# A change to a kernel

A Trainium2 kernel in Tile for eight cores. Each change is traced through the code before it is run; then its result is given, and at the end why.

## The inputs

From the reference program:

~~~python
D_MODEL = 1024
BATCH = 1
SEQ = 256
DEPTH = 2
CHUNK = 64
Q_BLOCK = 128
ATTN_HEADS = 4
ATTN_WIDTH = D_MODEL // 2
ATTN_HEAD_DIM = ATTN_WIDTH // (2 * ATTN_HEADS)
POOL_WINDOWS = (2, 4, 8, 16)
POOL_GROUPS = len(POOL_WINDOWS)
POOL_WIDTH = D_MODEL // 4
POOL_GROUP_DIM = POOL_WIDTH // POOL_GROUPS
LRU_WIDTH = D_MODEL // 4
LRU_BLOCKS = 4
LRU_BLOCK_DIM = LRU_WIDTH // LRU_BLOCKS
LRU_C = 8.0
CONV_WIDTH = 4
MIX_WIDTH = ATTN_WIDTH + POOL_WIDTH + LRU_WIDTH
IN_WIDTH = 3 * ATTN_WIDTH + POOL_WIDTH + 2 * LRU_WIDTH
IN_SPLITS = (ATTN_WIDTH, 2 * ATTN_WIDTH, 3 * ATTN_WIDTH,
             3 * ATTN_WIDTH + POOL_WIDTH, 3 * ATTN_WIDTH + POOL_WIDTH + LRU_WIDTH)
D_FF = ((8 * D_MODEL // 3 + 127) // 128) * 128
N_EXPERTS = 8
TOP_K = 2
MOE_BLOCK = 256
LN_EPS = 1e-5
HEAD_NORM_EPS = 1e-5
kernel_name = 'hybrid_diffattn_pool_rglru_moe_deepnorm'
~~~

The reference program's inputs, by name, type and shape, before any split over the cores:

~~~text
x: bfloat16 [1, 256, 1024]
w_in: bfloat16 [2, 1024, 2304]
w_out: bfloat16 [2, 1024, 1024]
attn_lambda: bfloat16 [2, 4, 64]
attn_subln_g: bfloat16 [2, 128]
pool_w: bfloat16 [2, 4, 64, 64]
pool_scale: bfloat16 [2, 256]
conv_w: bfloat16 [2, 4, 256]
conv_b: bfloat16 [2, 256]
lru_wa: bfloat16 [2, 4, 64, 64]
lru_ba: bfloat16 [2, 256]
lru_wi: bfloat16 [2, 4, 64, 64]
lru_bi: bfloat16 [2, 256]
lru_lambda: bfloat16 [2, 256]
ln1_g: bfloat16 [2, 1024]
ln1_b: bfloat16 [2, 1024]
ln2_g: bfloat16 [2, 1024]
ln2_b: bfloat16 [2, 1024]
ffn_w_gate: bfloat16 [1, 1024, 2816]
ffn_w_up: bfloat16 [1, 1024, 2816]
ffn_w_down: bfloat16 [1, 2816, 1024]
router_w: bfloat16 [1, 1024, 8]
moe_w_gate: bfloat16 [1, 8, 1024, 2816]
moe_w_up: bfloat16 [1, 8, 1024, 2816]
moe_w_down: bfloat16 [1, 8, 2816, 1024]
~~~

## The kernel

This version passes the check below. Parts that the changes do not touch are left out, as marked.

~~~python
import math
import concourse.tile as tile
import concourse.bass as bass
from concourse import mybir
A8 = ("core_a", "core_b", "hbm")
BF = mybir.dt.bfloat16
F32 = mybir.dt.float32
I32 = mybir.dt.int32
ACT = mybir.ActivationFunctionType
ALU = mybir.AluOpType
AX = mybir.AxisListType
GROUPS = [list(range(8))]
ALPHA = 4.0 ** 0.25
CAP = 128
LN_EPS = 1e-5
NEG = -1.0e30
def input_shard_spec():
    return {
        "w_out": (None, None, A8),
        "ffn_w_gate": (None, None, A8),
        "ffn_w_up": (None, None, A8),
        "ffn_w_down": (None, A8, None),
        "moe_w_gate": (None, A8, None, None),
        "moe_w_up": (None, A8, None, None),
        "moe_w_down": (None, A8, None, None),
    }
def kernel(tc, ins, outs):
# ... lines 28 to 32 left out
    grp = pid % 4
    def bcast(ap, n, axis=1):
        return ap
    import contextlib
    es = contextlib.ExitStack()
    with es:
        cst = es.enter_context(tc.sbuf_pool(name="cst", bufs=1))
        wp = es.enter_context(tc.sbuf_pool(name="wts", bufs=1))
        act = es.enter_context(tc.sbuf_pool(name="act", bufs=1))
        tmp = es.enter_context(tc.sbuf_pool(name="tmp", bufs=3))
        ps = es.enter_context(tc.psum_pool(name="ps", bufs=7))
        pw = es.enter_context(tc.psum_pool(name="pw", bufs=1))
        wbank = pw.tile([128, 512], F32, name="wbank")
        def bank(dt=F32, shape=None):
            t = ps.tile([128, 512] if dt == F32 else [128, 1024], dt, name="bank", tag="bank")
            return t
        s.preload_act_table_set("natural_log_exp_and_others")
        x_tok = act.tile([128, 2, 1024], BF, name="x_tok", tag="tok")
# ... lines 51 to 58 left out
        def after(d, *insts):
            for i_ in insts:
                tc.add_manual_dep(d.ins, i_.ins.name, mybir.DependencyInfo(mybir.DependencyClass.Sync, mybir.DependencyReason.DATA), reason="order of the loads")
            return d
        def load_w_in(l, *first):
            w_in_t.append(wp.tile([128, 8, 3, 128], BF, name=f"w_in{l}", tag="w_in", bufs=1))
            src = ins["w_in"][l].rearrange("(k p) c -> p k c", p=128)
            for j in range(3):
                off = c_s + a_s * (bases[j] - heads[j] - 256) + heads[j]
                off = nc.snap(off, engines=[mybir.EngineType.SP], min_val=0, max_val=2304 - 128)
                d = after(nc.sync.dma_start(out=w_in_t[l][:, :, j, :], in_=src[:, :, bass.ds(off, 128)]), *first)
            return d
        w_first = load_w_in(0)
        w_out_t = []
        def load_w_out(l, *first):
            w = wp.tile([128, 8, 128], BF, name=f"w_out{l}", tag=f"w_out{l}", bufs=1)
            src = ins["w_out"][l]
            after(nc.sync.dma_start(out=w[:, 0:4, :], in_=src[0:512, :].rearrange("(r p) d -> p r d", p=128)), *first)
            after(nc.sync.dma_start(out=w[0:64, 4:8, :], in_=src[768:1024, :].rearrange("(r p) d -> p r d", p=64)), *first)
            after(nc.sync.dma_start(out=w[64:128, 4:8, :], in_=src[512:768, :].rearrange("(r p) d -> p r d", p=64)), *first)
            w_out_t.append(w)
        prow = cst.tile([128, 128], BF, name="prow")
        v.memset(prow[:], 0.0)
        prow2 = cst.tile([64, 128], BF, name="prow2")
        goff = grp * 64
        lruw = cst.tile([64, 2, 3, 64], BF, name="lruw")
# ... lines 85 to 92 left out
        lam_in = cst.tile([128, 2, 4, 64], BF, name="lam_in")
# ... lines 94 to 97 left out
        fg = wp.tile([128, 8, 352], BF, name="fg", tag="fg")
        fu = wp.tile([128, 8, 352], BF, name="fu", tag="fu")
        fd = wp.tile([128, 3, 1024], BF, name="fd", tag="fd")
        after(nc.sync.dma_start(out=fg[:], in_=ins["ffn_w_gate"][0].rearrange("(k p) f -> p k f", p=128)), w_first)
        after(nc.sync.dma_start(out=fu[:], in_=ins["ffn_w_up"][0].rearrange("(k p) f -> p k f", p=128)), w_first)
        after(nc.sync.dma_start(out=fd[:, 0:2, :], in_=ins["ffn_w_down"][0][0:256].rearrange("(k p) f -> p k f", p=128)), w_first)
        fd_ld = after(nc.sync.dma_start(out=fd[0:96, 2, :], in_=ins["ffn_w_down"][0][256:352]), w_first)
        gb = cst.tile([128, 4, 128], BF, name="gb")
        wr_t = cst.tile([128, 8, 8], BF, name="wr_t")
        def load_late(first):
            for j, n in enumerate(("ln1_g", "ln1_b", "ln2_g", "ln2_b")):
                after(nc.sync.dma_start(out=gb[:, j, :], in_=ins[n][1, bass.ds(pid * 128, 128)].partition_broadcast(128)), first)
            after(nc.sync.dma_start(out=wr_t[:], in_=ins["router_w"][0].rearrange("(k p) e -> p k e", p=128)), first)
        mg = wp.tile([128, 8, 2816], BF, name="mg")
        mu = wp.tile([128, 8, 2816], BF, name="mu")
        md = wp.tile([128, 9, 1024], BF, name="md")
# ... lines 114 to 123 left out
        def stream(n, first):
            for _ in range(n):
                if bulk_i[0] >= len(bulk):
                    return
                o, i_ = bulk[bulk_i[0]]
                bulk_i[0] += 1
                after(nc.sync.dma_start(out=o, in_=i_), first)
        dmat = tmp.tile([128, 2, 256], F32, name="dmat", tag="ex", bufs=2)
        g.iota(dmat[:], pattern=[[-128, 2], [1, 256]], base=0, channel_multiplier=-1, allow_small_or_imprecise_dtypes=True)
        tcnt = tmp.tile([128, 256], F32, name="tcnt", tag="f256", bufs=7)
        g.iota(tcnt[:], pattern=[[1, 256]], base=1, channel_multiplier=0, allow_small_or_imprecise_dtypes=True)
        identf = cst.tile([128, 128], F32, name="identf")
        v.memset(identf[:], 1.0)
        g.affine_select(out=identf[:], in_=identf[:], pattern=[[-1, 128]], base=0, channel_multiplier=1, compare_op=ALU.is_equal, fill=0.0)
        ident = cst.tile([128, 128], BF, name="ident")
        v.tensor_copy(out=ident[:], in_=identf[:])
        onesm = cst.tile([128, 1], BF, name="onesm")
        v.memset(onesm[:], 1.0 / 1024)
        onesf = cst.tile([128, 128], F32, name="onesf")
        v.memset(onesf[:], 1.0)
        ones = cst.tile([128, 128], BF, name="ones")
        v.memset(ones[:], 1.0)
        triu = cst.tile([128, 128], BF, name="triu")
        v.memset(triu[:], 1.0)
        g.affine_select(out=triu[:], in_=triu[:], pattern=[[1, 128]], base=0, channel_multiplier=-1, compare_op=ALU.is_gt, fill=0.0)
        iota_c = cst.tile([128, 128], F32, name="iota_c")
        g.iota(iota_c[:], pattern=[[1, 128]], base=0, channel_multiplier=0, allow_small_or_imprecise_dtypes=True)
        qz = cst.tile([128, 2, 256], BF, name="qz")
        v.memset(qz[:], 0.0)
        mrow = cst.tile([128, 128], BF, name="mrow")
        v.memset(mrow[:], 0.0)
        v.memset(mrow[0:1, 0:64], 1.0)
        nrow = cst.tile([128, 128], BF, name="nrow")
        v.memset(nrow[:], 0.0)
        v.memset(nrow[0:1, 64:128], NEG)
        epsc = cst.tile([128, 1], F32, name="epsc")
        v.memset(epsc[:], 1e-5)
        onec = cst.tile([128, 1], F32, name="onec")
        v.memset(onec[:], 1.0)
        tinyc = cst.tile([128, 1], F32, name="tinyc")
        v.memset(tinyc[:], 1.0e-36)
        zpad = cst.tile([64, 260], BF, name="zpad")
        v.memset(zpad[:, 0:3], 0.0)
        def warm(n, rhs):
            for _ in range(n):
                pe.matmul(wbank[:, 0:256], ones[:], rhs, start=True, stop=True)
        hT = act.tile([128, 8, 256], BF, name="xT", tag="hT", bufs=1)
# ... lines 171 to 187 left out
        wtab = cst.tile([128, 4], F32, name="wtab")
        for i in range(4):
            v.memset(wtab[:, i:i + 1], float(2 << i))
        win = cst.tile([128, 1], F32, name="win")
        v.tensor_copy(out=win[:], in_=wtab[:, bass.ds(grp, 1)])
        g.tensor_scalar(out=tcnt[:], in0=tcnt[:], scalar1=win[:], scalar2=None, op0=ALU.min)
        after(s.activation(out=tcnt[:], in_=tcnt[:], func=ACT.Ln), xt_s)
        s.activation(out=tcnt[:], in_=tcnt[:], func=ACT.Exp, scale=-1.0)
        qmat = cst.tile([128, 2, 256], BF, name="qmat")
        for i in range(2):
            b1 = tmp.tile([128, 256], F32, name="b1", tag="f256", bufs=7)
# ... lines 199 to 205 left out
        par = cst.tile([128, 96], F32, name="par")
        s.copy(out=par[:, 64:84], in_=pps[:, 0:20])
        def P(i, p0=0, p1=128):
            return par[p0:p1, i:i + 1]
        L1G, L1B, L2G, L2B, CW, CB, BA, BI, LAM, PSC, SUB = 0, 16, 32, 48, 64, 72, 74, 76, 78, 80, 82
        lrug = cst.tile([64, 2, 4, 192], BF, name="lrug", tag="lrug", bufs=1)
        cbb = cst.tile([64, 2], BF, name="cbb")
        gbias = cst.tile([128, 2], F32, name="gbias")
        e_ = cst.tile([64, 8], F32, name="e_")
        u_ = cst.tile([64, 8], F32, name="u_")
        lsum = cst.tile([128, 2, 2], F32, name="lsum")
        drv = cst.tile([128, 16], F32, name="drv")
        def lru_params():
# ... lines 219 to 237 left out
            v.tensor_tensor(out=u_[:, 6:8], in0=u_[:, 6:8], in1=u_[:, 4:6], op=ALU.add)
            v.tensor_tensor(out=u_[:, 2:4], in0=u_[:, 2:4], in1=u_[:, 4:6], op=ALU.add)
            v.reciprocal(out=u_[:, 2:4], in_=u_[:, 2:4])
            v.tensor_tensor(out=u_[:, 6:8], in0=u_[:, 6:8], in1=u_[:, 2:4], op=ALU.mult)
            v.tensor_tensor(out=u_[:, 6:8], in0=u_[:, 6:8], in1=e_[:, 2:4], op=ALU.mult)
            v.tensor_scalar(out=e_[:, 0:2], in0=e_[:, 0:2], scalar1=0.0, scalar2=None, op0=ALU.max)
            e_done = v.tensor_tensor(out=e_[:, 0:2], in0=e_[:, 0:2], in1=u_[:, 6:8], op=ALU.add)
            v.tensor_scalar(out=drv[0:64, 0:2], in0=e_[:, 0:2], scalar1=-16.0, scalar2=None, op0=ALU.mult)
            v.tensor_scalar(out=drv[0:64, 2:4], in0=e_[:, 0:2], scalar1=-8.0, scalar2=None, op0=ALU.mult)
            v.tensor_scalar(out=drv[0:64, 4:6], in0=e_[:, 0:2], scalar1=16.0 * math.sqrt(0.5), scalar2=None, op0=ALU.mult)
            v.tensor_scalar(out=drv[64:128, 8:10], in0=par[64:128, PSC:PSC + 2], scalar1=-1.0, scalar2=None, op0=ALU.mult)
        def attn_params(first):
            linit = [0.8 - 0.6 * math.exp(-0.3 * l) for l in range(2)]
            for l in range(2):
                v.tensor_scalar(out=drv[:, 10 + l:11 + l], in0=P(SUB + l), scalar1=1.0 - linit[l], scalar2=None, op0=ALU.mult)
            lpr = tmp.tile([128, 2, 2, 64], F32, name="lpr", tag="f256", bufs=7)
            lv = lam_in[:].rearrange("p l (a b) d -> p l a b d", b=2)
            for l in range(2):
                after(v.tensor_tensor(out=lpr[:, l], in0=lv[:, l, :, 0, :], in1=lv[:, l, :, 1, :], op=ALU.mult), first)
            v.tensor_reduce(out=lsum[:], in_=lpr[:], axis=AX.X, op=ALU.add)
            s.activation(out=lsum[:], in_=lsum[:], func=ACT.Exp)
            for l in range(2):
                v.scalar_tensor_tensor(out=drv[:, 12 + l:13 + l], in0=lsum[:, l, 1:2], scalar=linit[l], in1=lsum[:, l, 0:1], op0=ALU.subtract, op1=ALU.subtract)
        gcol = cst.tile([128, 3, 8, 2], BF, name="gcol")
        aown = cst.tile([128, 8], F32, name="aown")
        def ln_params():
            pps2 = bank(BF)
            pe.transpose(pps2[:, 0:64], prow2[:], ident[0:64, 0:64])
            v.tensor_copy(out=par[:, 0:64], in_=pps2[:, 0:64])
            for n, (gi, bi) in enumerate(((L1G, L1B), (L2G, L2B), (L1G + 8, L1B + 8))):
                v.tensor_scalar(out=gcol[:, n, :, 0], in0=par[:, gi:gi + 8], scalar1=-1.0, scalar2=None, op0=ALU.mult)
                v.tensor_copy(out=gcol[:, n, :, 1], in_=par[:, bi:bi + 8])
            for n, c in enumerate((L1G, L1B, L2G, L2B)):
                v.tensor_scalar(out=aown[:, n:n + 1], in0=par[:, bass.ds(pid + c, 1)], scalar1=ALPHA, scalar2=None, op0=ALU.mult)
            for n, c in enumerate((L1G, L2G)):
                v.tensor_copy(out=aown[:, 4 + n:5 + n], in_=par[:, bass.ds(pid + c, 1)])
        csr = cst.tile([128, 1096], BF, name="csr")
        v.memset(csr[:], 0.0)
        srow = cst.tile([128, 256], BF, name="srow")
        v.memset(srow[:], 0.0)
        def fold(n, w, c0):
            M = w.shape[2]
            p = bank()
            for k in range(8):
                pe.matmul(p[0:2, 0:M], gcol[:, n, k, :], w[:, k, :], start=(k == 0), stop=(k == 7))
            s.copy(out=csr[0:2, c0:c0 + M], in_=p[0:2, 0:M])
        def allgather(out, in_, name):
            with tc.collective(replica_groups=GROUPS, shared_outs=[out], sems=1, stream=name) as cc:
                (r,) = cc.sems
                inc = cc.remote_dma_broadcast_einops(out, in_, remote_sem=r, repeat="R p f -> S p R f")
                cc.wait_inc(r, inc, acquire=[out])
        def alltoall(out, in_, name):
            with tc.collective(replica_groups=GROUPS, shared_outs=[out], sems=1, stream=name) as cc:
                (r,) = cc.sems
                inc = cc.remote_dma_broadcast_einops(out, in_, remote_sem=r, rearrange="R P S F -> S P R F")
                cc.wait_inc(r, inc, acquire=[out])
        def norm_stats(z, name, between):
            sp = bank()
            zsq = tmp.tile([128, 256], BF, name="zsq", tag="sq", bufs=2)
            s.activation(out=zsq[:], in_=z, func=ACT.Square)
            for i in range(2):
                pe.matmul(sp[:, i:i + 1], z[:, 128 * i:128 * i + 128], onesm[:], start=True, stop=True)
                pe.matmul(sp[:, 2 + i:3 + i], zsq[:, 128 * i:128 * i + 128], onesm[:], start=True, stop=True)
            s4 = tmp.tile([128, 4], F32, name="s4l")
            v.tensor_copy(out=s4[:, 0:2], in_=sp[:, 0:2])
            v.tensor_scalar(out=s4[:, 2:4], in0=sp[:, 2:4], scalar1=LN_EPS / 8, scalar2=None, op0=ALU.add)
            sall = act.tile([128, 8, 4], F32, name=f"sall_{name}")
            allgather(sall[:], s4[:], f"s{name}")
            between()
            return sall
        def stat_cols(sall, name):
            st = act.tile([128, 16], F32, name=f"st_{name}")
            v.tensor_reduce(out=st[:, 4:8], in_=sall[:].rearrange("p r c -> p c r"), axis=AX.X, op=ALU.add)
            v.scalar_tensor_tensor(out=st[:, 8:10], in0=st[:, 4:6], scalar=-1.0, in1=st[:, 4:6], op0=ALU.mult, op1=ALU.mult)
            v.tensor_tensor(out=st[:, 10:12], in0=st[:, 6:8], in1=st[:, 8:10], op=ALU.add)
            s.activation(out=st[:, 12:14], in_=st[:, 10:12], func=ACT.Ln)
            s.activation(out=st[:, 6:8], in_=st[:, 12:14], func=ACT.Exp, scale=-0.5)
            return st
        last_exp = [None]
        def table(name, first):
            return after(s.preload_act_table_set(name), first)
        def stat_rows(st, name, mean_too=True):
            cb = tmp.tile([128, 2, 2], BF, name="cb")
# ... lines 321 to 324 left out
            for i in range(2):
                pe.transpose(rp[0:2, 128 * i:128 * i + 128], cb[:, i, :], ident[:])
            v.tensor_copy(out=srow[0:2, :], in_=rp[0:2, 0:256])
            if not mean_too:
                return None
            bp = bank()
            mb = act.tile([128, 512], F32, name=f"mb_{name}", tag="mb", bufs=1)
            for j in (2, 3, 0, 1):
                dg = tmp.tile([128, 128], F32, name="dg", bufs=2)
                v.tensor_scalar(out=dg[:], in0=identf[:], scalar1=st[:, 4 + j:5 + j], scalar2=None, op0=ALU.mult)
                pe.matmul(bp[:, 128 * j:128 * j + 128], onesf[:], dg[:], start=True, stop=True)
                if j == 3:
                    s.copy(out=mb[:, 256:512], in_=bp[:, 256:512])
            s.copy(out=mb[:, 0:256], in_=bp[:, 0:256])
            return mb
        def residual(z, mb, n, name, first=None):
            r = act.tile([128, 256], F32, name=f"res_{name}", tag="res", bufs=1)
            r0 = g.tensor_tensor(out=r[:], in0=z[:], in1=mb[:, 0:256], op=ALU.subtract)
            if first is not None:
                after(r0, first)
            g.tensor_tensor(out=r[:], in0=r[:], in1=mb[:, 256:512], op=ALU.mult)
            g.tensor_scalar(out=r[:], in0=r[:], scalar1=aown[:, 2 * n:2 * n + 1], scalar2=aown[:, 2 * n + 1:2 * n + 2], op0=ALU.mult, op1=ALU.add)
            return r
        def scaled(res, n, name):
            rg = act.tile([128, 256], F32, name=f"rg_{name}", tag="resg", bufs=1)
            g.tensor_scalar(out=rg[:], in0=res, scalar1=aown[:, 4 + n:5 + n], scalar2=None, op0=ALU.mult)
            return rg
        def finish_z(zp, res, rg, n, name):
            z = act.tile([128, 256], BF, name=f"z_{name}", tag="z", bufs=2)
            zx = z
            if n is not None:
                zx = act.tile([128, 256], BF, name=f"zg_{name}", tag="zg", bufs=1)
                v.scalar_tensor_tensor(out=zx[:], in0=zp[:, 0:256], scalar=aown[:, 4 + n:5 + n], in1=rg[:], op0=ALU.mult, op1=ALU.add)
            else:
                v.tensor_tensor(out=z[:], in0=res, in1=zp[:, 0:256], op=ALU.add)
            zall = exchange_z(zx, name)
            if n is not None:
                v.tensor_tensor(out=z[:], in0=res, in1=zp[:, 0:256], op=ALU.add)
            return z, zall
        def exchange_z(z, name):
            zall = act.tile([128, 8, 256], BF, name=f"zall_{name}", tag="zall", bufs=2)
            allgather(zall[:], z[:], name)
            return zall
        def mixing(l, hT, kp, qp, stats=None):
            w = w_in_t[l]
            yT = act.tile([128, 256], BF, name="mix_yT")
            C0 = 704
            if stats is not None:
                st, mb = stats
                rb = mb[:, 256:512]
            def proj_T(dst, j, c0, c1):
                for k in range(8):
                    m = pe.matmul(dst[0:c1 - c0, 0:256], w[:, k, j, c0:c1], hT[:, k, :], start=(k == 0), stop=(k == 7 and stats is None))
                if stats is not None:
                    pe.matmul(dst[0:c1 - c0, 0:256], csr[:, C0 + 128 * j + c0:C0 + 128 * j + c1], srow[:], start=False, stop=True)
            def proj_tok(dst, j, c0, c1):
                n = c1 - c0
                for i in range(2):
                    for k in range(8):
                        pe.matmul(dst[:, n * i:n * i + n], hT[:, k, 128 * i:128 * i + 128], w[:, k, j, c0:c1], start=(k == 0), stop=(k == 7 and stats is None))
                    if stats is not None:
                        pe.matmul(dst[:, n * i:n * i + n], srow[:, 128 * i:128 * i + 128], csr[:, C0 + 128 * j + c0:C0 + 128 * j + c1], start=False, stop=True)
            if stats is not None:
                pe.matmul(kp[:, 0:256], csr[:, C0:C0 + 128], srow[:], start=False, stop=True)
                pe.matmul(qp[:, 0:256], csr[:, C0 + 128:C0 + 256], srow[:], start=False, stop=True)
            with tc.If(pid < 4) as cmp:
                vp = bank()
                kT = act.tile([128, 256], BF, name="mix_kT", tag="mix_kT", bufs=1)
                if stats is None:
                    v.tensor_copy(out=kT[:], in_=kp[:, 0:256])
                else:
                    v.tensor_tensor(out=kT[:], in0=kp[:, 0:256], in1=rb, op=ALU.mult)
                    rq = tmp.tile([128, 4], F32, name="rq")
                    v.tensor_scalar(out=rq[:, 0:2], in0=st[:, 6:8], scalar1=0.125, scalar2=None, op0=ALU.mult)
                    v.tensor_scalar(out=rq[:, 2:4], in0=st[:, 6:8], scalar1=-0.125, scalar2=None, op0=ALU.mult)
                s.copy(out=qz[0:64, 0, :], in_=qp[0:64, 0:256])
                v.tensor_copy(out=qz[64:128, 1, :], in_=qp[64:128, 0:256])
                order = (1, 0)
                sps, mxs, exs, pTs = {}, {}, {}, {}
                for b in order:
# ... lines 405 to 407 left out
                    for m in range(2):
                        pe.matmul(sps[b][:, m, :], qz[:, m, 128 * b:128 * b + 128], kT[:, 0:ke], start=True, stop=False)
                        pe.matmul(sps[b][:, m, ke - 128:ke], mrow[:], nrow[:], start=False, stop=True)
                proj_tok(vp, 2, 0, 128)
                warm(7, kT[:])
                vt = act.tile([128, 2, 128], BF, name="mix_vt", tag="mix_vt", bufs=1)
                for b in order:
                    mx = tmp.tile([128, 8], F32, name="mx")
                    mxs[b] = mx
                    v.tensor_reduce(out=mx[:, 0:2], in_=sps[b], axis=AX.X, op=ALU.max)
                    mxd = v.tensor_scalar(out=mx[:, 2:4], in0=mx[:, 0:2], scalar1=(-0.125 if stats is None else rq[:, 2 + b:3 + b]), scalar2=None, op0=ALU.mult)
                if l == 0:
                    attn_params(mxd)
                for b in order:
                    ke = 128 * (b + 1)
                    mx = mxs[b]
                    ex = tmp.tile([128, 2, 256], BF, name="ex", tag="exb", bufs=2)
# ... lines 425 to 427 left out
                for i in range(2):
                    if stats is None:
                        after(s.copy(out=vt[:, i, :], in_=vp[:, 128 * i:128 * i + 128]), exd)
                    else:
                        after(s.activation(out=vt[:, i, :], in_=vp[:, 128 * i:128 * i + 128], func=ACT.Copy, scale=st[:, 6 + i:7 + i]), exd)
                for b in order:
                    mx = mxs[b]
                    v.reciprocal(out=mx[:, 6:8], in_=mx[:, 4:6])
                    dgs = tmp.tile([128, 2, 128], BF, name="dgs", tag="dgs", bufs=4)
                    v.tensor_scalar(out=dgs[:, 0, :], in0=ident[:], scalar1=mx[:, 6:7], scalar2=None, op0=ALU.mult)
                    v.tensor_scalar(out=dgs[:, 1, :], in0=ident[:], scalar1=mx[:, 7:8], scalar2=drv[:, 12 + l:13 + l], op0=ALU.mult, op1=ALU.mult)
                    tp = bank()
                    for i in range(b + 1):
                        for m in range(2):
                            pe.matmul(tp[:, 128 * i:128 * i + 128], exs[b][:, m, 128 * i:128 * i + 128], dgs[:, m, :], start=(m == 0), stop=(m == 1))
                    pT = tmp.tile([128, 256], BF, name="pT", tag="pT", bufs=2)
                    pTs[b] = pT
                    if b == 1:
                        v.tensor_copy(out=pT[:, 0:256], in_=tp[:, 0:256])
                    else:
                        s.copy(out=pT[:, 0:128], in_=tp[:, 0:128])
                op_ = bank()
                rm = tmp.tile([128, 8], F32, name="rm", tag="mx")
                on = tmp.tile([128, 256], BF, name="on", tag="pd", bufs=2)
                sq = tmp.tile([128, 256], BF, name="sq", tag="sq", bufs=2)
# ... lines 453 to 462 left out
                s.activation(out=rm[:, 4:6], in_=rm[:, 2:4], func=ACT.Exp, scale=-0.5)
                tp = bank()
                for b in range(2):
                    dg2 = tmp.tile([128, 128], BF, name="dg2", bufs=2)
                    v.tensor_scalar(out=dg2[:], in0=ident[:], scalar1=rm[:, 4 + b:5 + b], scalar2=None, op0=ALU.mult)
                    pe.matmul(tp[:, 128 * b:128 * b + 128], on[:, 128 * b:128 * b + 128], dg2[:], start=True, stop=True)
                v.tensor_scalar(out=yT[:], in0=tp[:, 0:256], scalar1=drv[:, 10 + l:11 + l], scalar2=None, op0=ALU.mult)
            with cmp.Else():
                gp = bank()
                f64 = lambda nm: tmp.tile([64, 260], F32, name=nm, tag="f256", bufs=7)
                xpb = zpad
# ... lines 474 to 479 left out
                uT = act.tile([64, 256], BF, name="mix_uT", tag="mix_kT", bufs=1)
                s.copy(out=uT[:], in_=qp[0:64, 0:256])
                rp = bank()
                for j in range(4):
                    pe.matmul(rp[:, 0:256], lrug[:, l, j, 0:128], xpb[:, j:j + 256], start=(j == 0), stop=(j == 3))
                proj_T(gp, 2, 64, 128)
                xcp = bank()
                for j in range(4):
                    pe.matmul(xcp[0:64, 0:256], lrug[:, l, j, 128:192], xpb[:, j:j + 256], start=(j == 0), stop=(j == 3))
                th = act.tile([128, 256], F32, name="mix_th", tag="th")
                v.tensor_scalar(out=th[:], in0=rp[:, 0:256], scalar1=gbias[:, l:l + 1], scalar2=-44.0, op0=ALU.add, op1=ALU.max)
                xg = f64("mix_xg")[:, 0:256]
                if stats is None:
                    s.copy(out=xg[:], in_=gp[0:64, 0:256])
                else:
                    v.tensor_tensor(out=xg[:], in0=gp[0:64, 0:256], in1=rb[0:64, :], op=ALU.mult)
                s.activation(out=th[:], in_=th[:], func=ACT.Exp, scale=-1.0)
                s.activation(out=th[:], in_=th[:], func=ACT.Ln, scale=1.0, bias=onec[:])
                rv = f64("mix_rv")[:, 0:256]
                s.activation(out=rv[:], in_=th[0:64, :], func=ACT.Exp, scale=-1.0)
                a2 = f64("mix_a2")[:, 0:256]
                s.activation(out=a2[:], in_=rv[:], func=ACT.Exp, scale=drv[0:64, l:l + 1])
                hy = f64("mix_hy")[:, 0:256]
                s.activation(out=hy[:], in_=rv[:], func=ACT.Square, scale=drv[0:64, 4 + l:5 + l])
                iv = f64("mix_iv")[:, 0:256]
                s.activation(out=iv[:], in_=th[64:128, :], func=ACT.Exp, scale=-1.0)
                x2 = act.tile([64, 256], F32, name="mix_x2", tag="zg", bufs=1)
                s.activation(out=x2[:], in_=xg[:], func=ACT.Square, scale=math.sqrt(0.044715))
                av = f64("mix_av")[:, 0:256]
                yv = f64("mix_yv")[:, 0:256]
                v.tensor_scalar(out=yv[:], in0=rv[:], scalar1=drv[0:64, l:l + 1], scalar2=None, op0=ALU.mult)
                v.tensor_tensor(out=hy[:], in0=hy[:], in1=yv[:], op=ALU.add)
                v.scalar_tensor_tensor(out=a2[:], in0=a2[:], scalar=-1.0, in1=hy[:], op0=ALU.add, op1=ALU.min)
                v.tensor_tensor(out=a2[:], in0=a2[:], in1=yv[:], op=ALU.max)
                s.activation(out=a2[:], in_=a2[:], func=ACT.Ln, scale=-1.0, bias=tinyc[0:64, :])
                s.activation(out=a2[:], in_=a2[:], func=ACT.Exp, scale=0.5)
                s.activation(out=av[:], in_=rv[:], func=ACT.Exp, scale=drv[0:64, 2 + l:3 + l])
                v.scalar_tensor_tensor(out=x2[:], in0=x2[:], scalar=1.0, in1=xg[:], op0=ALU.add, op1=ALU.mult)
                v.tensor_scalar(out=x2[:], in0=x2[:], scalar1=-27.0, scalar2=None, op0=ALU.max)
                v.scalar_tensor_tensor(out=iv[:], in0=xcp[0:64, 0:256], scalar=P(CB + l, 0, 64), in1=iv[:], op0=ALU.add, op1=ALU.mult)
                v.tensor_tensor(out=a2[:], in0=a2[:], in1=iv[:], op=ALU.mult)
                hh = yv
                v.tensor_tensor_scan(out=hh[:], data0=av[:], data1=a2[:], initial=0.0, op0=ALU.mult, op1=ALU.add)
                s.activation(out=x2[:], in_=x2[:], func=ACT.Exp, scale=-2.0 * math.sqrt(2.0 / math.pi))
                s.activation(out=x2[:], in_=x2[:], func=ACT.Ln, scale=1.0, bias=onec[0:64, :])
# ... lines 525 to 528 left out
                for i in range(2):
                    pe.matmul(up[:, 64 * i:64 * i + 64], uT[:, 128 * i:128 * i + 128], lruw[:, l, 2, :], start=True, stop=True)
                ut = act.tile([128, 2, 64], BF, name="mix_ut", tag="mix_vt", bufs=1)
                for i in range(2):
                    if stats is None:
                        s.copy(out=ut[:, i, :], in_=up[:, 64 * i:64 * i + 64])
                    else:
                        s.activation(out=ut[:, i, :], in_=up[:, 64 * i:64 * i + 64], func=ACT.Copy, scale=st[:, 6 + i:7 + i])
# ... lines 537 to 542 left out
        def out_proj(l, yT, between):
            yall = act.tile([128, 8, 256], BF, name=f"yall{l}", tag="yall", bufs=1)
            allgather(yall[:], yT[:], f"y{l}")
            between()
            zp = bank()
            for r in range(8):
                pe.matmul(zp[:, 0:256], w_out_t[l][:, r, :], yall[:, r, :], start=(r == 0), stop=(r == 7))
            return zp
        xres0 = act.tile([128, 256], F32, name="xres0", tag="res", bufs=1)
# ... lines 552 to 554 left out
        stream(2, fd_ld)
        rg = scaled(xres0[:], 0, "a0")
        zp = out_proj(0, yT, lambda: fold(0, fg[:], 0))
        z, zall = finish_z(zp, xres0[:], rg, 0, "a0")
        fold(0, fu[:], 352)
        sall = norm_stats(z[:], "a0", lambda: warm(4, z[:]))
        FM = (128, 128, 96)
        gps = [bank() for _ in range(3)]
        firsts = []
        for f in range(3):
            M = FM[f]
            for k in range(8):
                firsts.append(pe.matmul(gps[f][0:M, 0:256], fg[:, k, 128 * f:128 * f + M], zall[:, k, :], start=(k == 0), stop=False))
        load_w_in(1, firsts[0])
        load_w_out(1, firsts[0])
        stream(4, firsts[0])
        st = stat_cols(sall, "a0")
        mb = stat_rows(st, "a0")
        rb = mb[:, 256:512]
        for f in range(3):
            M = FM[f]
            pe.matmul(gps[f][0:M, 0:256], csr[:, 128 * f:128 * f + M], srow[:], start=False, stop=True)
        tl = table("silu_and_others", last_exp[0])
        srs = []
        for f in range(3):
            M = FM[f]
            gs = tmp.tile([128, 260], F32, name="gs", tag="f256", bufs=7)[0:M, 0:256]
            v.tensor_tensor(out=gs, in0=gps[f][0:M, 0:256], in1=rb[0:M, :], op=ALU.mult)
            t = tmp.tile([128, 260], F32, name="t", tag="f256", bufs=7)[0:M, 0:256]
            sl = after(s.activation(out=t, in_=gs, func=ACT.Silu), tl)
            gs_last = g.tensor_tensor(out=t, in0=t, in1=rb[0:M, :], op=ALU.mult)
            srs.append(t)
        table("natural_log_exp_and_others", sl)
        hid = act.tile([128, 3, 256], BF, name="hid")
        for f in range(3):
            M = FM[f]
            ups = bank()
            for k in range(8):
                pe.matmul(ups[0:M, 0:256], fu[:, k, 128 * f:128 * f + M], zall[:, k, :], start=(k == 0), stop=False)
            pe.matmul(ups[0:M, 0:256], csr[:, 352 + 128 * f:352 + 128 * f + M], srow[:], start=False, stop=True)
            v.tensor_tensor(out=hid[0:M, f, :], in0=srs[f], in1=ups[0:M, 0:256], op=ALU.mult)
        res = residual(z, mb, 0, "a0", gs_last)
        rg = scaled(res[:], 1, "b0")
        fs = act.tile([128, 8, 256], BF, name="fs", tag="fs", bufs=1)
        for c in range(4):
            dp = bank()
            for cc in range(2):
                j = 2 * c + cc
                for f in range(3):
                    M = FM[f]
                    pe.matmul(dp[:, 256 * cc:256 * cc + 256], fd[0:M, f, 128 * j:128 * j + 128], hid[0:M, f, :], start=(f == 0), stop=(f == 2))
            o = fs[:, 2 * c:2 * c + 2, :].rearrange("p a t -> p (a t)")
            if c % 2 == 0:
                v.tensor_copy(out=o, in_=dp[:])
            else:
                s.copy(out=o, in_=dp[:])
        fr = act.tile([128, 8, 256], BF, name="fr", tag="yall", bufs=1)
        alltoall(fr[:], fs[:], "f0")
        fold(1, w_in_t[1][:].rearrange("p k j c -> p k (j c)"), 704)
        warm(4, fs[:, 7, :])
        zp = bank()
        for r in range(8):
            pe.matmul(zp[:, 0:256], ident[:], fr[:, r, :], start=(r == 0), stop=(r == 7))
        z, zall = finish_z(zp, res[:], rg, 1, "b0")
        sall = norm_stats(z[:], "b0", lambda: warm(12, z[:]))
        kp = bank()
        for k in range(8):
            m = pe.matmul(kp[:, 0:256], w_in_t[1][:, k, 0, :], zall[:, k, :], start=(k == 0), stop=False)
        qp = bank()
        for k in range(8):
            pe.matmul(qp[:, 0:256], w_in_t[1][:, k, 1, :], zall[:, k, :], start=(k == 0), stop=False)
        load_late(m)
        stream(7, m)
        st = stat_cols(sall, "b0")
        mb = stat_rows(st, "b0")
        yT = mixing(1, zall, kp, qp, (st, mb))
        fold(2, wr_t[:], 1088)
        for k in range(8):
            g.tensor_scalar(out=wr_t[:, k, :], in0=wr_t[:, k, :], scalar1=P(L1G + 8 + k), scalar2=None, op0=ALU.mult)
        res = residual(z, mb, 1, "b0")
        zp = out_proj(1, yT, lambda: warm(10, yT[:]))
        z, zall = finish_z(zp, res[:], None, None, "a1")
        sall = norm_stats(z[:], "a1", lambda: warm(12, z[:]))
        lps = [bank(), bank()]
        for i in range(2):
            for k in range(8):
                m = pe.matmul(lps[i][:, 0:8], zall[:, k, 128 * i:128 * i + 128], wr_t[:, k, :], start=(k == 0), stop=False)
        stream(99, m)
        tps = []
        for i in range(2):
            tp = bank(BF)
            tps.append(tp)
            for k in range(8):
                pe.transpose(tp[:, 128 * k:128 * k + 128], zall[:, k, 128 * i:128 * i + 128], ident[:])
        st = stat_cols(sall, "a1")
        stat_rows(st, "a1", mean_too=False)
        for i in range(2):
            pe.matmul(lps[i][:, 0:8], srow[:, 128 * i:128 * i + 128], csr[:, 1088:1096], start=False, stop=True)
        lg = act.tile([128, 2, 8], F32, name="lg")
        m8 = act.tile([128, 2, 8], F32, name="m8")
        mo = act.tile([128, 2], F32, name="mo")
        mob = act.tile([128, 2], BF, name="mob")
        for i in range(2):
            v.tensor_scalar(out=lg[:, i, :], in0=lps[i][:, 0:8], scalar1=st[:, 6 + i:7 + i], scalar2=None, op0=ALU.mult)
        for i in range(2):
            v.max(out=m8[:, i, :], in_=lg[:, i, :])
        for i in range(2):
            v.tensor_scalar(out=mob[:, i:i + 1], in0=lg[:, i, bass.ds(pid, 1)], scalar1=m8[:, i, 1:2], scalar2=None, op0=ALU.is_ge)
        po = bank()
        pe.matmul(po[:, 0:1], triu[:], mob[:, 0:1], start=True, stop=True)
        pe.matmul(po[:, 1:2], ones[:], mob[:, 0:1], start=True, stop=False)
        pe.matmul(po[:, 1:2], triu[:], mob[:, 1:2], start=False, stop=True)
        v.tensor_copy(out=mo[:], in_=mob[:])
        pos1 = act.tile([128, 2], F32, name="pos1")
        v.tensor_copy(out=pos1[:], in_=po[:, 0:2])
        pe.matmul(po[:, 4:5], ones[:], mob[:, 0:1], start=True, stop=False)
        pe.matmul(po[:, 4:5], ones[:], mob[:, 1:2], start=False, stop=True)
        cntc = act.tile([128, 1], I32, name="cntc")
        v.tensor_scalar(out=cntc[:], in0=po[:, 4:5], scalar1=1.0, scalar2=float(CAP), op0=ALU.max, op1=ALU.min)
        n_r = nc.tensor.value_load(cntc[0:1, 0:1], min_val=1, max_val=CAP)
        shp = nc.tensor.shape_register(0)
        pe.move_shape([shp], [[(1, n_r)]])
        so = act.tile([128, 2, 128], BF, name="so")
        for i in range(2):
            so_d = v.tensor_scalar(out=so[:, i, :], in0=iota_c[:], scalar1=pos1[:, i:i + 1], scalar2=mo[:, i:i + 1], op0=ALU.is_equal, op1=ALU.mult)
        ht = act.tile([128, 2, 1024], BF, name="h_tok", tag="tok")
        nmr = act.tile([128, 2], F32, name="nmr", tag="nmr", bufs=1)
        v.scalar_tensor_tensor(out=nmr[:], in0=st[:, 4:6], scalar=-1.0, in1=st[:, 6:8], op0=ALU.mult, op1=ALU.mult)
        for i in range(2):
            s.activation(out=ht[:, i, :], in_=tps[i][:], func=ACT.Identity, scale=st[:, 6 + i:7 + i], bias=nmr[:, i:i + 1])
        gt = act.tile([128, 2, 8], F32, name="gt")
        mk = act.tile([128, 2, 8], BF, name="mk")
        mkf = act.tile([128, 2, 8], F32, name="mkf")
        sc = act.tile([128, 2, 4], F32, name="sc")
        for i in range(2):
            after(v.tensor_scalar(out=mkf[:, i, :], in0=lg[:, i, :], scalar1=m8[:, i, 1:2], scalar2=None, op0=ALU.is_ge), so_d)
            v.tensor_copy(out=mk[:, i, :], in_=mkf[:, i, :])
            v.tensor_scalar(out=sc[:, i, 0:1], in0=m8[:, i, 0:1], scalar1=-1.0, scalar2=None, op0=ALU.mult)
            s.activation(out=sc[:, i, 1:2], in_=m8[:, i, 1:2], func=ACT.Exp, bias=sc[:, i, 0:1])
            s.activation(out=sc[:, i, 2:3], in_=sc[:, i, 1:2], func=ACT.Ln, scale=1.0, bias=onec[:])
            v.tensor_tensor(out=sc[:, i, 3:4], in0=sc[:, i, 0:1], in1=sc[:, i, 2:3], op=ALU.subtract)
            gt_x = s.activation(out=gt[:, i, :], in_=lg[:, i, :], func=ACT.Exp, bias=sc[:, i, 3:4])
            v.tensor_tensor(out=gt[:, i, :], in0=gt[:, i, :], in1=mkf[:, i, :], op=ALU.mult)
        xg = act.tile([128, 8, 128], BF, name="xg", tag="th")
        for h in range(2):
            gp = bank()
            for kk in range(4):
                k = 4 * h + kk
                for i in range(2):
                    gat = pe.matmul(gp[:, 128 * kk:128 * kk + 128], ht[:, i, 128 * k:128 * k + 128], so[:, i, :], start=(i == 0), stop=(i == 1))
            for kk in range(4):
                k = 4 * h + kk
                gi, bi = P(L1G + 8 + k), P(L1B + 8 + k)
                if kk % 2 == 0:
                    xg_v = v.tensor_scalar(out=xg[:, k, :], in0=gp[:, 128 * kk:128 * kk + 128], scalar1=gi, scalar2=bi, op0=ALU.mult, op1=ALU.add)
                else:
                    xg_s = s.activation(out=xg[:, k, :], in_=gp[:, 128 * kk:128 * kk + 128], func=ACT.Identity, scale=gi, bias=bi)
        pp = bank()
        after(pe.matmul(pp[:, 0:8], triu[:], mk[:, 0, :], start=True, stop=True), gat)
        pe.matmul(pp[:, 8:16], ones[:], mk[:, 0, :], start=True, stop=False)
        pe.matmul(pp[:, 8:16], triu[:], mk[:, 1, :], start=False, stop=True)
        pos = act.tile([128, 2, 8], F32, name="pos")
        s.copy(out=pos[:], in_=pp[:, 0:16].rearrange("p (i e) -> p i e", i=2))
        tl = after(table("silu_and_others", gt_x), xg_s)
        xres = act.tile([128, 2, 128], F32, name="xres", tag="res", bufs=1)
        for i in range(2):
            after(g.tensor_tensor(out=xres[:, i, :], in0=ht[:, i, bass.ds(pid * 128, 128)], in1=gb[:, 0, :], op=ALU.mult), xg_v)
            g.tensor_tensor(out=xres[:, i, :], in0=xres[:, i, :], in1=gb[:, 1, :], op=ALU.add)
            g.tensor_scalar(out=xres[:, i, :], in0=xres[:, i, :], scalar1=ALPHA, scalar2=None, op0=ALU.mult)
        mds = {}
        c = 9
        for (pool, n, tag) in ((act, 2, "hT"), (wp, 1, "w_out0"), (wp, 2, "fu"), (wp, 3, "fd"), (wp, 3, "w_in"), (wp, 1, "w_out1"), (cst, 1, "lrug")):
            o = pool.tile([128, n, 1024], BF, name=f"md{c}", tag=tag, bufs=1)
            after(nc.sync.dma_start(out=o[:], in_=dsrc[:, c:c + n, :]), m)
            for j in range(n):
                mds[c + j] = o[:, j, :]
            c += n
        def mdt(f):
            return md[:, f, :] if f < 9 else mds[f]
        gub = [(bank(), bank()) for _ in range(2)]
        y0, y1 = bank(), bank()
        cbk = bank(BF)
        for b2 in gub:
            for b in b2:
                after(v.memset(b[:], 0.0), so_d)
        hm = wp.tile([128, 22, 128], BF, name="hm", tag="fg")
        ge = act.tile([128, 8, 256], BF, name="ge", tag="fs", bufs=1)
        sgs = {}
        def one_hot(e):
            sgs[e] = sg = tmp.tile([128, 2, 128], BF, name="sg", tag="dgs", bufs=4)
            for i in range(2):
                v.tensor_scalar(out=sg[:, i, :], in0=iota_c[:], scalar1=pos[:, i, e:e + 1], scalar2=gt[:, i, e:e + 1], op0=ALU.is_equal, op1=ALU.mult)
        def combine(e):
            c0 = 256 * (e % 4)
            for i in range(2):
                pe.transpose(cbk[:, c0 + 128 * i:c0 + 128 * i + 128], sgs[e][:, i, :], ident[:])
            s.copy(out=ge[:, e, :], in_=cbk[:, c0:c0 + 256])
        for f0 in range(0, 22, 4):
            n = min(4, 22 - f0)
            gps, ups = gub[f0 // 4 % 2]
            for (dst, w) in ((gps, mg), (ups, mu)):
                for ff in range(n):
                    f = f0 + ff
                    for k in range(8):
                        pe.matmul(dst[:, 128 * ff:128 * ff + 128].shape_from_register(shp), w[:, k, 128 * f:128 * f + 128], xg[:, k, :].shape_from_register(shp), start=(k == 0), stop=(k == 7))
            nn = 128 * n
            if 4 <= f0 < 20:
                combine(f0 // 2 - 2)
                combine(f0 // 2 - 1)
            if f0 < 16:
                one_hot(f0 // 2)
                one_hot(f0 // 2 + 1)
            t = tmp.tile([128, 512], F32, name="tm", tag="ex", bufs=2)
            sl = after(s.activation(out=t[:, 0:nn], in_=gps[:, 0:nn], func=ACT.Silu), tl)
            v.tensor_tensor(out=hm[:, f0:f0 + n, :].rearrange("p f c -> p (f c)"), in0=t[:, 0:nn], in1=ups[:, 0:nn], op=ALU.mult)
        for f in range(22):
            for (j, y) in ((0, y0), (1, y1)):
                pe.matmul(y[:], hm[:, f, :], mdt(f)[:, 512 * j:512 * j + 512], start=(f == 0), stop=(f == 21))
        table("natural_log_exp_and_others", sl)
        ys = act.tile([128, 8, 128], BF, name="ys", tag="mb")
        v.tensor_copy(out=ys[:, 0:4, :].rearrange("p a b -> p (a b)"), in_=y0[:])
        s.copy(out=ys[:, 4:8, :].rearrange("p a b -> p (a b)"), in_=y1[:])
        yr = act.tile([128, 8, 128], BF, name="yr")
        alltoall(yr[:], ys[:], "m1")
        warm(10, ys[:, 6:8, :].rearrange("p a b -> p (a b)"))
        zt = bank()
        for i in range(2):
            for e in range(8):
                pe.matmul(zt[:, 128 * i:128 * i + 128], ge[:, e, 128 * i:128 * i + 128], yr[:, e, :], start=(e == 0), stop=(e == 7))
        z2 = act.tile([128, 2, 128], F32, name="z2", tag="zg", bufs=1)
        st = act.tile([128, 4], F32, name="stf")
        jk = tmp.tile([128, 260], F32, name="jk", tag="f256", bufs=7)[:, 0:128]
        for i in range(2):
            v.scalar_tensor_tensor(out=z2[:, i, :], in0=xres[:, i, :], scalar=1.0, in1=zt[:, 128 * i:128 * i + 128], op0=ALU.mult, op1=ALU.add, accum_out=st[:, i:i + 1])
            s.activation(out=jk[:], in_=z2[:, i, :], func=ACT.Square, accum_out=st[:, 2 + i:3 + i])
        sp4 = act.tile([128, 4], F32, name="sp4", tag="s4f", bufs=1)
        v.tensor_scalar(out=sp4[:, 0:2], in0=st[:, 0:2], scalar1=1.0 / 1024, scalar2=None, op0=ALU.mult)
        v.tensor_scalar(out=sp4[:, 2:4], in0=st[:, 2:4], scalar1=1.0 / 1024, scalar2=LN_EPS / 8, op0=ALU.mult, op1=ALU.add)
        sall = act.tile([128, 8, 4], F32, name="sall")
        allgather(sall[:], sp4[:], "s1")
        z2g = act.tile([128, 2, 128], F32, name="z2g", tag="resg", bufs=1)
        for i in range(2):
            g.tensor_tensor(out=z2g[:, i, :], in0=z2[:, i, :], in1=gb[:, 2, :], op=ALU.mult)
        sf = stat_cols(sall, "fin")
        nmf = act.tile([128, 2], F32, name="nmf", tag="nmr", bufs=1)
        v.scalar_tensor_tensor(out=nmf[:], in0=sf[:, 4:6], scalar=-1.0, in1=sf[:, 6:8], op0=ALU.mult, op1=ALU.mult)
        yo = act.tile([128, 2, 128], BF, name="yo", tag="z", bufs=2)
        oall = act.tile([128, 2, 8, 128], BF, name="oall", tag="yall", bufs=1)
        for i in range(2):
            v.scalar_tensor_tensor(out=z2g[:, i, :], in0=z2g[:, i, :], scalar=sf[:, 6 + i:7 + i], in1=gb[:, 3, :], op0=ALU.mult, op1=ALU.add)
            v.scalar_tensor_tensor(out=yo[:, i, :], in0=gb[:, 2, :], scalar=nmf[:, i:i + 1], in1=z2g[:, i, :], op0=ALU.mult, op1=ALU.add)
            allgather(oall[:, i], yo[:, i, :], f"o{i}")
            nc.sync.dma_start(out=outs[0][0, 128 * i:128 * i + 128, :].rearrange("p (r d) -> p r d", r=8), in_=oall[:, i])
~~~

## The check

Each version is built for the chip and then run in the instruction-level simulator with its race detector on. The run must end, and the outputs must be finite and agree with the reference within bounds. A version can fail by a data race, a semaphore race, a deadlock, NaN or inf, wrong values, a read of memory that it has not written, or a refusal by the build. The simulator fills memory that was never written with NaN and refuses most reads of bytes that still belong to an earlier tile. Tile gives a tile its slot at its first write; tiles of one tag take their slots in the order in which the code first writes them, while other ready work may be reordered; a deadlock over slots is found when the kernel is built. The race detector takes semaphore waits and drains, with what follows from them, as order. Queue order serves between TensorE's matmuls and transposes, except in the row-tile case below; on another engine it does not order a compute instruction's write after an earlier compute instruction's read, whatever the distance. It also counts as data races, when nothing orders them, two engines on one PSUM bank and 32-partition quadrant, reads included; two matmuls from different row tiles of one tiling mode into one bank and quadrant; and two Pool instructions in which different Q7 cores both read or both write the same 16 partitions, the cores being counted from each operand's start partition. A wait on an engine's compute instruction covers its earlier compute instructions. Most reads of SBUF or PSUM bytes last written under another tensor's name are refused, padding included.

## Change 1, to the kernel above

~~~diff
--- before.py
+++ after.py
@@ -585,7 +585,7 @@
             gs_last = g.tensor_tensor(out=t, in0=t, in1=rb[0:M, :], op=ALU.mult)
             srs.append(t)
         table("natural_log_exp_and_others", sl)
-        hid = act.tile([128, 3, 256], BF, name="hid")
+        hid = act.tile([128, 4, 256], BF, name="hid", tag="hid", bufs=1)
         for f in range(3):
             M = FM[f]
             ups = bank()
@@ -713,7 +713,11 @@
         after(pe.matmul(pp[:, 0:8], triu[:], mk[:, 0, :], start=True, stop=True), gat)
         pe.matmul(pp[:, 8:16], ones[:], mk[:, 0, :], start=True, stop=False)
         pe.matmul(pp[:, 8:16], triu[:], mk[:, 1, :], start=False, stop=True)
+        pe.matmul(pp[:, 16:24], ones[:], mk[:, 0, :], start=True, stop=False)
+        pe.matmul(pp[:, 16:24], ones[:], mk[:, 1, :], start=False, stop=True)
+        most = act.tile([128, 1], I32, name="most")
         pos = act.tile([128, 2, 8], F32, name="pos")
+        v.tensor_reduce(out=most[:], in_=pp[:, 16:24], axis=AX.X, op=ALU.max)
         s.copy(out=pos[:], in_=pp[:, 0:16].rearrange("p (i e) -> p i e", i=2))
         tl = after(table("silu_and_others", gt_x), xg_s)
         xres = act.tile([128, 2, 128], F32, name="xres", tag="res", bufs=1)
@@ -781,6 +785,49 @@
         for i in range(2):
             for e in range(8):
                 pe.matmul(zt[:, 128 * i:128 * i + 128], ge[:, e, 128 * i:128 * i + 128], yr[:, e, :], start=(e == 0), stop=(e == 7))
+        most_r = nc.values_load(most[0:1, 0:1], min_val=0, max_val=256)
+        with tc.If(most_r > CAP):
+            iota2 = tmp.tile([128, 128], F32, name="iota2", tag="dg", bufs=2)
+            g.iota(iota2[:], pattern=[[1, 128]], base=CAP, channel_multiplier=0, allow_small_or_imprecise_dtypes=True)
+            so2 = act.tile([128, 2, 128], BF, name="so2", tag="zg", bufs=1)
+            for i in range(2):
+                v.tensor_scalar(out=so2[:, i, :], in0=iota2[:], scalar1=pos1[:, i:i + 1], scalar2=mo[:, i:i + 1], op0=ALU.is_equal, op1=ALU.mult)
+            xg2 = act.tile([128, 8, 128], BF, name="xg2", tag="th")
+            for k in range(8):
+                gp = bank()
+                for i in range(2):
+                    pe.matmul(gp[:, 0:128], ht[:, i, 128 * k:128 * k + 128], so2[:, i, :], start=(i == 0), stop=(i == 1))
+                v.tensor_scalar(out=xg2[:, k, :], in0=gp[:, 0:128], scalar1=P(L1G + 8 + k), scalar2=P(L1B + 8 + k), op0=ALU.mult, op1=ALU.add)
+            hm2 = wp.tile([128, 22, 128], BF, name="hm2", tag="fg")
+            for f in range(22):
+                gu = bank()
+                for (c, w) in ((0, mg), (128, mu)):
+                    for k in range(8):
+                        pe.matmul(gu[:, c:c + 128], w[:, k, 128 * f:128 * f + 128], xg2[:, k, :], start=(k == 0), stop=(k == 7))
+                t2 = tmp.tile([128, 128], F32, name="t2", tag="dg", bufs=2)
+                s.activation(out=t2[:], in_=gu[:, 0:128], func=ACT.Silu)
+                v.tensor_tensor(out=hm2[:, f, :], in0=t2[:], in1=gu[:, 128:256], op=ALU.mult)
+            ys2 = act.tile([128, 8, 128], BF, name="ys2", tag="mb")
+            for j in range(2):
+                yb = bank()
+                for f in range(22):
+                    pe.matmul(yb[:], hm2[:, f, :], mdt(f)[:, 512 * j:512 * j + 512], start=(f == 0), stop=(f == 21))
+                v.tensor_copy(out=ys2[:, 4 * j:4 * j + 4, :].rearrange("p a b -> p (a b)"), in_=yb[:])
+            ge2 = act.tile([128, 8, 256], BF, name="ge2", tag="fs", bufs=1)
+            for e in range(8):
+                tp = bank(BF)
+                for i in range(2):
+                    sg2 = tmp.tile([128, 128], BF, name="sg2", tag="dg2", bufs=2)
+                    v.tensor_scalar(out=sg2[:], in0=iota2[:], scalar1=pos[:, i, e:e + 1], scalar2=gt[:, i, e:e + 1], op0=ALU.is_equal, op1=ALU.mult)
+                    pe.transpose(tp[:, 128 * i:128 * i + 128], sg2[:], ident[:])
+                s.copy(out=ge2[:, e, :], in_=tp[:, 0:256])
+            yr2 = act.tile([128, 8, 128], BF, name="yr2", tag="hid", bufs=1)
+            alltoall(yr2[:], ys2[:], "m2")
+            zt2 = bank()
+            for i in range(2):
+                for e in range(8):
+                    pe.matmul(zt2[:, 128 * i:128 * i + 128], ge2[:, e, 128 * i:128 * i + 128], yr2[:, e, :], start=(e == 0), stop=(e == 7))
+            v.tensor_tensor(out=xres[:].rearrange("p i d -> p (i d)"), in0=xres[:].rearrange("p i d -> p (i d)"), in1=zt2[:, 0:256], op=ALU.add)
         z2 = act.tile([128, 2, 128], F32, name="z2", tag="zg", bufs=1)
         st = act.tile([128, 4], F32, name="stf")
         jk = tmp.tile([128, 260], F32, name="jk", tag="f256", bufs=7)[:, 0:128]
~~~

### Trace

1. Hunks in order.
 - Hunk 1: `hid` grows from [128,3,256] to [128,4,256] BF, 1536 to 2048 bytes, with tag "hid" and bufs=1.
 - Hunk 2: two matmuls into `pp[:, 16:24]`, a new `most` [128,1] I32, and a DVE max-reduce of PSUM into it.
 - Hunk 3: `values_load` of `most`, then `tc.If(most_r > CAP)` holding a second expert pass. It uses tags "dg", "zg", "th", "fg", "mb", "dg2", "fs", "hid" and "bank", and collective stream "m2". It ends by adding `zt2` into `xres`.

2. `hid`. Slices 0, 1 and 2 are written for `0:M` rows and read as `hid[0:M, f, :]`. Slice 3 is written and read by nobody under that name. `yr2` is 8·128·2 = 2048 bytes, so the slot fits both. Its earlier readers are the `dp` matmuls of layer 0, long before `alltoall(yr2[:], ys2[:], "m2")`. The collective writes all of `yr2` and declares it in `shared_outs`/`acquire`.

3. Count in `pp`. Does `start=True` on `pp[:, 16:24]` harm columns 0 to 15? The PSUM page of the Trainium skill says a first matmul clears bits over the bank, not data. Groups 0:8 and 8:16 are finished, so their values stay. The second matmul has start=False on columns whose bits the first one just set, so it adds. `ones.T @ mk` over both blocks gives each expert's total in every row. Closed.

4. The bank of `pp` now has two readers, DVE (`tensor_reduce`) and ACT (`s.copy`). Unordered, they would be a bank conflict. Both address the one tile `pp`, and Tile serializes two engines on the same bank within a tensor. The reduce reads one PSUM input, writes SBUF, shape [128,8] to [128,1]; max accumulates no sum, and counts up to 256 are exact in fp32 and in I32. `most` is written before `most[0:1, 0:1]` is loaded.

5. Bank slots near `pp`. After it the code takes four `gub` banks, `y0`, `y1` and `cbk`, seven in all, so one of them needs `pp` released. The release now also depends on the reduce, which depends only on early PE work (`mk`, itself after `so_d`). Nothing in the reduce needs a later bank, so no cycle.

6. Do all cores take one branch? `mk` comes from `lg`, made of gathered `zall`, gathered `sall`, and `wr_t`/`csr[:, 1088:1096]` scaled alike everywhere. Pid-dependent pieces include `mob`, `aown` and `xres`; `most` uses none of these directly. All eight cores see the same number, so "m2" is entered by all or by none.

7. Tag "dg", bufs=2. `iota2` is written first and read last by `sg2`. `t2` is written 22 times between. Would trip f=1 need the slot of `iota2`? Slots come from a free pool, not a fixed rotation: f=0 takes the other slot, its release follows `v.tensor_tensor(out=hm2[:, 0, :] ...)`, and f=1, f=10 and f=21 take it again. That leaves one slot cycling and `iota2` intact. Both tiles are 512 bytes, like `dg`. "dg2" is 256 bytes, and `sg2` dies after its transpose.

8. Other shared tags. "zg": `so2` (512 bytes) follows layer 1's `x2`, is last read by the `gp` matmuls, then `z2` follows in code order. "th": `xg2` after `xg`, whose readers are the gate/up matmuls. "fg": `hm2` after `hm`, read by the `y0`/`y1` matmuls already issued. "mb": `ys2` after `ys`, read by the "m1" send and `warm(10, ...)`. "fs": `ge2` after `ge`, read by the `zt` matmuls before the block. Each older reader precedes the new first write, and no new tile waits on a later one.

9. Tiles whose lives grow include `ht` ("tok"), `pos1`, `mo`, `pos`, `gt`, `mg`, `mu`, `md` and `mds`. No later tile takes their tags. The loop reuses the name `c`, but `mdt` reads only `f`, so the file's later lines are unaffected.

10. Banks inside the block. `zt` is live throughout, leaving six. `gp`, `gu`, `yb`, `tp` and `zt2` each hold one and are released in turn. In `gu`, ACT reads 0:128 after both matmul groups (same-bank tracking), and DVE's read follows `t2`. `yb` is 512 fp32, exactly one bank. Transposes write BF into a BF bank with adjacent full runs.

11. Values if taken. `iota2` spans 128..255 (`base=CAP`), so `so2` selects tokens with position at least 128 and `ge2` carries their gates. A core without overflow has `so2` zero, `xg2` equal to the bias, and finite `ys2`. Its `ge2` weights are zero, so it contributes 0. The first pass covers 0..127. `xres` gains `zt2` before `z2` sums `xres` and `zt`. If not taken, `xres` is untouched and arithmetic equals the earlier kernel's.

12. Activation tables. `Silu` runs in the block after `natural_log_exp_and_others` was preloaded. The ScalarE page says a missing function gives garbage, but that a back-end pass puts a load before every activation that needs one, so Silu, and Ln/Exp afterwards, get theirs.

13. Space, 32-byte padding, printed tiles only. wts 136192; cst 15584; act 39776 before the change; tmp 20576. Sum 212128. Growth is 512 for `hid` plus 32 for `most`, giving 212672. The SBUF page's roughly 208 KiB is about 212,800, so about 150 bytes remain. Left-out lines might hold more tiles; on the printed ones it fits.

14. Engines: `iota2` is Pool into SBUF; no Pool instruction touches PSUM. The DVE instructions take at most one PSUM tensor input. The add into `xres` follows Pool's writes of `xres` by tile tracking. A collective within `tc.If` is unusual, and the Trainium skill does not say how its semaphores behave there; step 6 shows its participants agree.

15. Weighing: no printed line yields a race, a cycle or a wrong value. The riskiest new access is the remote write of `yr2` inside the conditional, closed by `shared_outs=[out]` with `cc.wait_inc(r, inc, acquire=[out])` and by the uniform `most`. Residual doubts are the tight space and the conditional collective. The forecast is a pass.

Verdict before the run: it passes the check (chance of passing: 70 in 100).

### Result

The version deadlocked.

~~~text
concourse.bass_interp.DeadlockException: Deadlock detected!
Tile bank_1928 (needed by I-1921, BassTileConditionalBlock from kernel.py::789) is waiting for a slot of tag 'bank' (without tag= or offset=, a tile's tag is its name) of pool 'ps' (bufs=7); only 1 of that tag's slots is held (by bank_1890), but this control-flow block can't start until as many are free as its body uses.
If the tiles on a line above must be live at the same time, raise bufs= for their tag or give some of them another tag.
Core 0, ins I-2542, InstTensorScalarPtr from kernel.py::835 deadlocked waiting for instruction I-2538, InstTensorTensor from kernel.py::830 to complete in instruction I-2542
Core 0, ins I-2542, InstTensorScalarPtr from kernel.py::835 deadlocked waiting for instruction I-1925, InstTensorScalarPtr from kernel.py::794 to start in instruction I-2542
Core 0, ins I-2543, InstActivation from kernel.py::836 deadlocked waiting for instruction I-2542, InstTensorScalarPtr from kernel.py::835 to complete in instruction I-2543
Core 0, ins I-2544, InstTensorScalarPtr from kernel.py::835 deadlocked waiting for instruction I-2538, InstTensorTensor from kernel.py::830 to complete in instruction I-2544
Core 0, ins I-2544, InstTensorScalarPtr from kernel.py::835 deadlocked waiting for instruction I-2542, InstTensorScalarPtr from kernel.py::835 to start in instruction I-2544
Core 0, ins I-2544, InstTensorScalarPtr from kernel.py::835 deadlocked waiting for instruction I-1925, InstTensorScalarPtr from kernel.py::794 to start in instruction I-2544
Core 0, ins I-2545, InstActivation from kernel.py::836 deadlocked waiting for instruction I-2543, InstActivation from kernel.py::836 to complete in instruction I-2545
Core 0, ins I-2545, InstActivation from kernel.py::836 deadlocked waiting for instruction I-2544, InstTensorScalarPtr from kernel.py::835 to complete in instruction I-2545
[cut]
~~~

## Trying a fix

The first line says the block at 789, `with tc.If(most_r > CAP):`, cannot start: its body needs every one of the 7 slots of tag 'bank' and bank_1890 holds one. By the code that holder is `zt`: its matmuls precede the block, its only readers are the `z2` sums at 835, after it. Those sums wait for 830, the add of `zt2`, and for 794, `so2` in tag "zg", both inside the block; so the cycle closes. Step 10 counted six free banks as enough because each body tile is released in turn, but the block can't start until as many slots are free as its body uses. This repair empties `zt` first. Moving its matmuls behind the block would keep `ge` in tag "fs" while `ge2` wants it. Adding `zt` into `xres` needs no new tile; `z2` then copies and sums `xres`. No other body tag is held across by a printed tile.

~~~diff
--- before.py
+++ after.py
@@ -786,4 +786,5 @@
             for e in range(8):
                 pe.matmul(zt[:, 128 * i:128 * i + 128], ge[:, e, 128 * i:128 * i + 128], yr[:, e, :], start=(e == 0), stop=(e == 7))
+        v.tensor_tensor(out=xres[:].rearrange("p i d -> p (i d)"), in0=xres[:].rearrange("p i d -> p (i d)"), in1=zt[:, 0:256], op=ALU.add)
         most_r = nc.values_load(most[0:1, 0:1], min_val=0, max_val=256)
         with tc.If(most_r > CAP):
@@ -833,5 +834,5 @@
         jk = tmp.tile([128, 260], F32, name="jk", tag="f256", bufs=7)[:, 0:128]
         for i in range(2):
-            v.scalar_tensor_tensor(out=z2[:, i, :], in0=xres[:, i, :], scalar=1.0, in1=zt[:, 128 * i:128 * i + 128], op0=ALU.mult, op1=ALU.add, accum_out=st[:, i:i + 1])
+            v.scalar_tensor_tensor(out=z2[:, i, :], in0=xres[:, i, :], scalar=0.0, in1=xres[:, i, :], op0=ALU.mult, op1=ALU.add, accum_out=st[:, i:i + 1])
             s.activation(out=jk[:], in_=z2[:, i, :], func=ACT.Square, accum_out=st[:, 2 + i:3 + i])
         sp4 = act.tile([128, 4], F32, name="sp4", tag="s4f", bufs=1)
~~~

`zt` is released by an add that the block itself must follow, since its body rewrites `xres`; all 7 banks can then be free. With finite `xres`, 0 times `xres` plus `xres` is `xres`, and the fp32 sum with `zt` is the former one. No space is added. The deadlock may have hidden a fault of the collective in the arm, of the table load for Silu, or of a slot held by an unprinted line; these weigh moderately. Chance of passing: 72 in 100.

The patched version passed the check.

The run confirms that emptying `zt` before the block cures the deadlock for the check; it was not run on a chip. It does not show that the arm was taken. "the fp32 sum with `zt` is the former one" holds only when the arm is skipped: otherwise `zt2` is now added last, which may round differently. Given up is the freedom to add `zt` later. No other printed place needs mending.

## Why change 1 failed

The deciding rule comes from the message: a control-flow block whose body uses only fresh tiles of a tag starts only when as many slots of that tag are free as its whole body uses, at most the tag's `bufs`. Releasing body tiles one by one does not lower that demand. Before the change no such block stood between the matmuls into `zt` and their readers, so those readers could run and free the bank.

On a chip. The build stops while the instructions are being ordered, so no program exists and nothing reaches a chip.

The trace in hindsight. Step 10 went wrong: "`zt` is live throughout, leaving six. `gp`, `gu`, `yb`, `tp` and `zt2` each hold one and are released in turn." The six was right, but `gu = bank()` makes a fresh tile on each of 22 trips. The body's 8 + 22 + 2 + 8 + 1 = 41 fresh banks and the outside tile live across the block were printed; that the block waits for its whole demand is printed only in the message. Step 15's claim that no printed line yields a cycle fell with step 10.

Steps 7 and 8 also went tile by tile, but their conclusions hold: the patched version keeps those tags and tiles as they were.

Step 15's riskiest place, the conditional collective, was not the fault. The patched version keeps `alltoall(yr2[:], ys2[:], "m2")` in the arm. `cc.wait_inc` executes nothing by default there; dependents of `yr2` wait for the count.

The counts in steps 5 and 13 hold for the printed tiles.

To carry over. When a `tc.If` body takes tiles of a tag, above all in loops, compare the number of fresh tiles in its whole body, at most the tag's `bufs`, with the slots left by tiles live across the block. Reading an outside tile out before the block frees its slot; reusing a few tiles allocated in the block bounds the demand.
